# A change to a kernel

A Trainium2 kernel in raw Bass. Each change is traced through the code before it is run; then its result is given, and at the end why.

## The inputs

From the reference program:

~~~python
D_MODEL = 1024
BATCH = 1
SEQ = 256
DEPTH = 1
N_META = 16
CHUNK = 128
PAD_FRONT = CHUNK - N_META
D_MIX = D_MODEL
RET_HEADS = 4
RET_DK = D_MIX // 2 // RET_HEADS
RET_DV = D_MIX // 2 // RET_HEADS
MLSTM_HEADS = 4
MLSTM_DH = D_MIX // 2 // MLSTM_HEADS
CONV_K = 5
N_EXPERTS = 16
EC_CAPACITY = 2
D_FF = 128 * ((8 * D_MODEL // 3 + 127) // 128)
ROPE_BASE = 10000.0
EPS = 1e-6
NEG = -1e30
RET_QK = RET_HEADS * RET_DK
RET_V = RET_HEADS * RET_DV
ML_W = MLSTM_HEADS * MLSTM_DH
N_GATES = 4 * MLSTM_HEADS
PROJ_SIZES = (RET_QK, RET_QK, RET_V, RET_V, ML_W, ML_W, ML_W, ML_W, N_GATES)
PROJ_COLS = sum(PROJ_SIZES)
SPLIT_AT = tuple(int(s) for s in np.cumsum(PROJ_SIZES)[:-1])
DEPTH_2 = 2
N_EVEN = (DEPTH_2 + 1) // 2
N_ODD = DEPTH_2 // 2
NEG_INF = -1e30
Q_BLOCK = 128
FOX_WIDTH = D_MODEL // 2
FOX_HEAD_DIM = 64
FOX_HEADS = FOX_WIDTH // FOX_HEAD_DIM
SC_WIDTH = D_MODEL - FOX_WIDTH
SC_GROUPS = SC_WIDTH // 64
SC_K = 3
LRU_WIDTH = D_MODEL
LRU_BW = 256
RG_CONV_K = 4
def setup_inputs(seed=0):
    out = dict(first_inputs(seed))
    for name, value in second_inputs(seed + 1).items():
        if name != "x":
            out[name + "_2"] = value
    return out
def setup_inputs(seed=0):
    import zlib
    import numpy as np
    out = dict(_drawn_inputs(seed))
    spreads = {}
    factors = {'conv_b': 4.062,
     'g_mix_post_2': 2.719,
     'g_cross_pre_2': 3.533,
     'g_cross_post_2': 3.046,
     'g_ffn_pre_2': 2.792,
     'g_ffn_post_2': 4.259,
     'c_conv_b_2': 4.679,
     'c_b_a_2': 60.135,
     'c_b_i_2': 23.503}
    for name, (base, spread) in spreads.items():
        noise = np.random.default_rng([zlib.crc32(name.encode()), seed]).standard_normal(out[name].shape)
        drawn = base * np.exp(spread * noise) if base else spread * noise
        out[name] = jnp.asarray(drawn.astype(out[name].dtype))
    for name, factor in factors.items():
        out[name] = (out[name] * factor).astype(out[name].dtype)
    return out
~~~

## The kernel

This version passes the check below. Parts that the changes do not touch are left out, as marked.

~~~python
from contextlib import ExitStack
import numpy as np
import concourse.bass as bass
from concourse import mybir
P = 128
F32 = mybir.dt.float32
F32R = mybir.dt.float32r
U32 = mybir.dt.uint32
ALU = mybir.AluOpType
ACT = mybir.ActivationFunctionType
AX = mybir.AxisListType
D = 1024
# ... lines 13 to 19 left out
EXP = 16
CAP = 2 * T // EXP
DFF = 2816
FT = DFF // P
# ... lines 24 to 27 left out
SLOTS = 11
SLOT = KT * 256
CSLOTS = 5
CSLOT = 2 * SLOT
ESLOTS = 8
DOWN_END = [-(-DFF * (g + 1) // D) for g in range(ESLOTS)]
DOWN_SLOT = [(D * (j + 1) - 1) // DFF for j in range(FT)]
# ... lines 35 to 43 left out
VEC_AT = {}
for _tile, _rows in enumerate(VEC_ROWS):
# ... lines 46 to 51 left out
VEC_COUNT = [sum(n for _, n in rows) for rows in VEC_ROWS]
# ... lines 53 to 94 left out
def build(nc, t, out):
    with ExitStack() as ctx:
# ... lines 97 to 102 left out
        def S(name):
            if name not in sems:
                sems[name] = ctx.enter_context(nc.semaphore(name))
            return sems[name]
        bank = [ctx.enter_context(nc.psum_tensor(f"bank{i}", [P, 512], F32)) for i in range(8)]
        W = sb("weight_ring", SLOTS * SLOT)
# ... lines 109 to 124 left out
        def vec_cols(name, n):
            tile, at, _ = VEC_AT[name]
            return VC[:, tile * P + at:tile * P + at + n]
        cursor = [0]
        def z(cols, at=None):
# ... lines 130 to 158 left out
        mvT, moT, rkT, rqT, rvT, rgT = (z(H * T) for _ in range(6))
        rk_rq = Z[:, cursor[0] - 4 * H * T:cursor[0] - 2 * H * T]
        mv, rv = z(TT * 512), z(TT * 512)
        xtok = Z[:, cursor[0] - 2 * TT * 512:cursor[0]]
        DEC = z(H * TT * T)
        dist_fwd, dist_bwd = z(256 + T), z(256 + T)
        dist_both = Z[:, cursor[0] - 2 * (256 + T):cursor[0]]
        bar_fwd, bar_bwd = z(T), z(384)
        cosT, sinT = z(T), z(T)
        pick = z(8 * P)
        z(P)
        into = z(64)
        rows = [z(T) for _ in range(7)]
        assert cursor[0] <= ARENA, cursor[0]
        vrow = QKP[:, 0:256]
        xnorm = tiles(DEC[:, 0:TT * D], TT)
        mix_high_a = rounded("mixer_high_a", "weight_ring", CSLOTS * CSLOT, 7 * T)
        mix_high_b = rounded("mixer_high_b", "arena", 24816, T)
        mix_low = rounded("mixer_low", "arena", 0, KT * T)
        gw_split = rounded("gate_weights_split", "arena", 12000, KT * P)
        gw_high = gw_split.rearrange("p (t s g c) -> p t s g c", t=KT, s=2, g=2)[:, :, 0, :, 0:8]
        gw_low = gw_split.rearrange("p (t s g c) -> p t s g c", t=KT, s=2, g=2)[:, :, 1, :, 0:8]
        gw_raw = GW[:].rearrange("p (t g c) -> p t g c", t=KT, g=2)
        def mix_high(i):
            return mix_high_a[:, T * i:T * i + T] if i < 7 else mix_high_b
        def qk_tile(i):
            return (i + H) % (2 * H)
        li, lf, Bf, Bb, rowt, sf, Mr = rows
        zrow = Mr
        floors = tiles(QKP[:, 0:8 * T], 8)
        head_denom, head_square = SQ[:, 1632:1632 + T], SQ[:, 1632 + T:1632 + 2 * T]
        ret_squares = QKP[:, 0:H * T]
        sines = [cosT, sinT]
        unit_rows = nc.dram_tensor("unit_rows", (16, T), F32).ap()
        def stabs(n):
            if n < 3:
                return pick[:, T * n:T * n + T]
            return dist_both[:, T * (n - 3):T * (n - 2)] if n < 6 else sines[n - 6]
        def hm_rstd(h):
            return pick[:, T * h:T * h + T] if h < 3 else dist_both[:, 0:T]
        ret_rstd = QK[:, H * T:2 * H * T]
        HM = mvT
        RET = rvT
        kT2 = z(2 * KT * 256, 0)
        v2 = z(2 * 2 * D, 4096)
        kvw = z(2 * 2 * D, 8192)
        mm = z(2 * KT * 256, 12288)
        mem_gains = VC[:, 192:208]
        utok = z(TT * D, 16384)
        counts = z(TT * 2 * EXP, 19456)
        token_rows = z(TT * EXP * 2, 19552)
        choice_tables = z(21280 - 19456, 19456)
        STe = z(TT * MPAD, 21088)
        xs = z(KT * MPAD, 21280)
        th = z(P * HF, 21808)
        hidT = z(P * HF, 23216)
        iota_row = z(T, 24624)
        aff = z(TT * EXP, 24896)
        u2 = z(KT * T, 19456)
# ... lines 218 to 223 stand in the diff
        memtok = z(2 * D, 12288)
        mT = z(KT * 256, 14336)
        o = 21808
        logitsT, affW, picked, running, vals = (z(n, o + T * i) for i, n in enumerate((T, T, T, T, 40)))
        ys = SQ[:, 0:512]
        Se = SQ[:, 512:768]
        xs_tok = SQ[:, 768:1280]
        htok = hT[:, 0:2 * D]
        x2 = z(2 * D, 8192)
        GAIN = z(2 * D, 10240)
        YG = z(2 * D, 12288)
        x_high = rounded("input_high", "arena", 14336, 2 * D)
        x_low = rounded("input_low", "arena", 16384, 2 * D)
        y_low = rounded("mixed_low", "arena", 18432, 2 * D)
        y_high = rounded("mixed_high", "weight_ring", CSLOTS * CSLOT, 2 * D)
        ring = rounded("weights_ring", "weight_ring", 0, CSLOTS * CSLOT)
        WORK = 20480
        fq, fk, fv, fb = (z(1024, WORK + 1024 * i) for i in range(4))
        fox_rows = rounded("fox_rows", "arena", WORK + 4096, 384)
        fc = hT[:, 0:1024]
        cu = hT[:, 1024:1024 + 4 * 258]
        fox_e = [SQ[:, 0:384], SQ[:, 384:768]]
        fox_pt = [SQ[:, 768:1152], SQ[:, 1152:1536]]
        frow, frow2, frow3 = YG[:, 0:256], YG[:, 256:512], YG[:, 512:768]
        fpick = YG[:, 768:1792]
        fox_pick = rounded("fox_pick_high", "arena", 12288 + 768, 1024)
        fox_bar = SQ[:, 1536:1920]
        f_high, f_low = y_high[:, 0:64], y_high[:, 64:128]
        lgate, lu = z(2048, WORK), z(2048, WORK + 2048)
        lup = hT[:, 0:8 * 259]
        ta, ti, lr = YG, z(2048, 0), z(2048, 4096)
        xq = z(2048, WORK)
        att_e = [z(512, WORK + 2048), z(512, WORK + 2560)]
        att_pt = [z(512, WORK + 3072), z(512, WORK + 3584)]
        hid_high_a = rounded("hidden_high_a", "arena", WORK, 4096)
        hid_high_b = rounded("hidden_high_b", "arena", 0, 1536)
        hid_low_b = rounded("hidden_low_b", "hT", 0, 1536)
        fth = [SQ[:, 1152:1664], SQ[:, 1664:2176]]
        def hidden_high(k):
            return hid_high_a[:, 512 * k:512 * k + 512] if k < 8 else hid_high_b[:, 512 * (k - 8):512 * (k - 8) + 512]
        def hidden_low(k):
            if k < 4:
                return y_high[:, 512 * k:512 * k + 512]
            if k < 8:
                return y_low[:, 512 * (k - 4):512 * (k - 4) + 512]
            return hid_low_b[:, 512 * (k - 8):512 * (k - 8) + 512]
        A_CHUNKS = [("w_in", c) for c in (8, 9, 10, 11, 12, 13, 0, 1, 2, 3, 4, 5, 14, 15, 6, 7)]
        A_CHUNKS += [("w_out", c) for c in range(4)]
        NA = len(A_CHUNKS)
        AB_OUT = (2, 3, 0, 1)
        C_CHUNKS = [("ab", c) for c in (4, 5, 0, 1, 2, 3, 6, 8, 10, 7, 9, 11)]
        C_CHUNKS += [("ab_out", c) for c in AB_OUT]
        for L in range(2):
            if L == 1:
                C_CHUNKS += [("c_in", c) for c in (4, 5, 6, 7)] + [("c_gates", 0)] + [("c_in", c) for c in (0, 1, 2, 3)]
                C_CHUNKS += [("c_out", c) for c in range(4)]
            C_CHUNKS += [(f"xq{L}", c) for c in range(4)] + [(f"xo{L}", c) for c in range(4)]
            for c in range(FT // 2):
                C_CHUNKS += [(f"gate{L}", c), (f"up{L}", c)]
# ... lines 283 to 294 stand in the diff
                self.taken = {"act": 0, "dve": 0}
                self.last = {}
            def add(self, bank_no, taker):
                before = self.last.get(bank_no)
                self.entries.append((bank_no, taker, before))
                self.taken[taker] += 1
                self.last[bank_no] = (taker, self.taken[taker])
                return len(self.entries) - 1
        pj = Projections()
        A_FIRST = [pj.add(k % 4 if k < 24 else k % 2, "act") for k in range(32)]
        A_OUT = [pj.add(k % 4, "dve") for k in range(8)]
        JUNCTIONS = 7
        ACC = [0, 0, 0, 4, 0, 0, 4]
        GAINS = [("final_norm_g", None, "g_mix_pre_2", 0), ("g_mix_post_2", 0, "g_cross_pre_2", 0),
                 ("g_cross_post_2", 0, "g_ffn_pre_2", 0), ("g_ffn_post_2", 0, "g_mix_pre_2", 1),
                 ("g_mix_post_2", 1, "g_cross_pre_2", 1), ("g_cross_post_2", 1, "g_ffn_pre_2", 1),
                 ("g_ffn_post_2", 1, None, None)]
        def acc_bank(j, t, half):
            return bank[ACC[j] + 2 * t + half]
        def feature_bank(j, t, half):
            return bank[4 - ACC[j] + 2 * t + half]
        C = {}
        def in_projections(keys, takers, j, banks=None):
            pj.last.clear()
            for n, (key, taker) in enumerate(zip(keys, takers)):
                C[key] = pj.add(banks[n] if banks else 4 - ACC[j] + n if j and n < 2 else n % 4, taker)
        for L in range(2):
            if L == 0:
                in_projections([("ab", c) for _, c in C_CHUNKS[0:12]], ["act"] * 8 + ["dve", "act", "act", "dve"], 0)
            else:
                in_projections([("c_in", c) for c in (4, 5, 6, 7)] + [("c_gates", k) for k in (0, 4, 1, 5, 2, 6, 3, 7)]
                               + [("c_in", c) for c in (0, 1, 2, 3)], ["act"] * 16, 3, [0, 1, 2, 3] * 3 + [4, 5, 6, 7])
            in_projections([("xq", L, c) for c in range(4)], ["act"] * 4, 1 + 3 * L)
            in_projections([(name, L, c) for c in range(FT // 2) for name in ("gate", "up")], ["dve"] * FT, 2 + 3 * L)
        OUT_ENDS = {("ab_out", AB_OUT[-1]): 1, ("xo0", 3): 2, ("down0", FT // 2 - 1): 3,
                    ("c_out", 3): 4, ("xo1", 3): 5, ("down1", FT // 2 - 1): 6}
        TURNED = [("xq0", 0), ("xq0", 1), ("gate0", 0), ("up0", 0), ("c_in", 4), ("c_in", 5),
                  ("xq1", 0), ("xq1", 1), ("gate1", 0), ("up1", 0)]
        chunk_used = []
        outs_used = 0
        for name, c in C_CHUNKS:
            L = int(name[-1]) if name[-1].isdigit() else None
            if (name, c) in TURNED:
                chunk_used.append((S("turn_ready"), TURNED.index((name, c)) + 1))
                continue
            if name in ("ab", "c_in"):
                entry = C[name, c]
            elif name == "c_gates":
                entry = C["c_gates", 7]
            elif name[:-1] in ("xq", "gate", "up"):
                entry = C[name[:-1], L, c]
            elif (name, c) in OUT_ENDS:
                chunk_used.append((S("acc_ready"), 4 * OUT_ENDS[name, c] + 4))
                continue
            else:
                outs_used += 1
                chunk_used.append((S("out_used"), outs_used))
                continue
            chunk_used.append((S("proj_ready"), entry + 1))
        split_chunks = [k for k, (name, c) in enumerate(C_CHUNKS) if name != "c_gates"]
        split_index = {k: n for n, k in enumerate(split_chunks)}
        def raw_slot(k):
            return W[:, (k % CSLOTS) * CSLOT:(k % CSLOTS) * CSLOT + SLOT]
        def second_half(k):
            return W[:, (k % CSLOTS) * CSLOT + SLOT:(k % CSLOTS + 1) * CSLOT]
# ... lines 360 to 363 left out
        def chunk_landed(eng, k):
            s = k % CSLOTS
            eng.wait_ge(landed(s), 16 * (A_USES[s] + B_USES[s] + k // CSLOTS + 1))
# ... lines 367 to 372 left out
        def proj_ready(eng, k):
            eng.wait_ge(S("proj_ready"), k + 1)
# ... lines 375 to 377 left out
        def vec_row_load(eng, tile, name, n):
# ... lines 379 to 382 left out
            eng.dma_start(vrow[at:at + n, tile * P:(tile + 1) * P], flat.rearrange("(r f) -> r f", f=P))\
# ... lines 384 to 390 left out
        block = ctx.enter_context(nc.Block())
        @block.sync
        def _(sp):
            x, meta = t["x"][0], t["meta_tokens"]
            xt = tiles(xtok, TT)
            sp.dma_start(xt[META:P, 0, :], x[0:P - META, :]).then_inc(S("tokens_landed"), 16)
            sp.dma_start(xt[0:META, 0, :], meta).then_inc(S("tokens_landed"), 16)
            sp.dma_start(xt[0:META, 2, :], x[2 * P - META:SEQ, :]).then_inc(S("x_landed"), 16)
            w_in = t["w_in"][0].rearrange("(t p) n -> p t n", p=P)
            w_out = t["w_out"][0].rearrange("(t p) n -> p t n", p=P)
            def stab_load(n):
                r = 4 * (n % 2) + n // 2
                sp.dma_start(stabs(n), unit_rows[r:r + 1].to_broadcast([P, T]))                  .then_inc(S("stab_landed" if n < 3 else "late_stab_landed"), 16)
            for k, (name, c) in enumerate(A_CHUNKS):
                if k >= CSLOTS:
                    sp.wait_ge(S("proj_ready"), 2 * (k - CSLOTS + 1))
                src = w_in if name == "w_in" else w_out
                sp.dma_start(tiles(raw_slot(k), KT), src[:, :, 256 * c:256 * c + 256]).then_inc(landed(k % CSLOTS), 16)
                if k == 0:
                    for name, n in VEC_ROWS[0][6:]:
                        vec_row_load(sp, 0, name, n)
                    for name, n in VEC_ROWS[1]:
                        vec_row_load(sp, 1, name, n)
                if k == 12:
                    sp.wait_ge(S("stab_ready"), 1)
                    sp.dma_start(unit_rows[0:8], sf[0:8]).then_inc(S("rows_stored"), 16)
                if k == 13:
                    sp.wait_ge(S("rows_stored"), 16)
                    for n in range(3):
                        stab_load(n)
                    sp.wait_ge(S("floor_ready"), 1)
                    sp.dma_start(unit_rows[8:16], Mr[0:8]).then_inc(S("rows_stored"), 16)
                if k == 14:
                    sp.wait_ge(S("rows_stored"), 32)
                    sp.dma_start(QKP[:, 0:8 * T], unit_rows[8:16].rearrange("(a r) n -> a (r n)", a=1).to_broadcast([P, 8 * T]))                      .then_inc(S("rows_stored"), 16)
                if k == 15:
                    sp.wait_ge(S("pool_mixer"), H * TT)
                    sp.wait_ge(S("rot_out"), 2 * H)
                    for n in range(3, 8):
                        stab_load(n)
            sp.dma_start(tiles(RW[:], KT), t["w_router"][0].rearrange("(t p) n -> p t n", p=P))\
              .then_inc(S("router_w_landed"), 16)
            sp.wait_ge(S("gates_ready"), 1)
            sp.dma_start(tiles(GW[:, 0:64], KT), t["ab_w_in_2"][0].rearrange("(t p) n -> p t n", p=P)[:, :, 1536:1544])\
              .then_inc(S("fox_w_landed"), 16)
            def expert_slot(s):
                return W[:, s * DFF:(s + 1) * DFF]
            mem = t["mem_2"][0].rearrange("(i p) n -> p i n", p=P)
            def last_a_use(s):
                lo, hi = s * DFF // CSLOT, ((s + 1) * DFF - 1) // CSLOT
                return max(max(k for k in range(NA) if k % CSLOTS == a) for a in range(lo, min(hi, CSLOTS - 1) + 1)) + 1
            def pair_slot(g):
                return W[:, 2 * g * DFF:2 * (g + 1) * DFF]
            def rows_of(name, e):
                return t[name][0][e:e + 1].rearrange("a (p t) n -> p (a t n)", p=P)
            def first_gate_load(s):
# ... lines 447 to 452 stand in the diff
                sp.dma_start(kvw[:], src[:, 4 * D * q:4 * D * (q + 1)]).then_inc(S("kv_landed"), 16)
            def last_down_load():
                src = rows_of("w_down", EXP - 1)
                at = 2 * (PAIRS - 2) * DFF
                sp.dma_start(W[:, at:at + DFF], src[:, at:at + DFF]).then_inc(landed(PAIRS - 2), 16)
                sp.dma_start(W[:, at + DFF:at + 2 * DFF], src[:, at + DFF:at + 2 * DFF]).then_inc(landed(2 * (PAIRS - 2) + 1), 16)
                g = PAIRS - 1
                sp.wait_ge(S("up_used"), 8 * EXP)
                mid = (ESLOTS - 1) * DFF
                sp.dma_start(W[:, 2 * g * DFF:mid], src[:, 2 * g * DFF:mid]).then_inc(landed(g), 16)
                sp.dma_start(W[:, mid:LAST_ROWS], src[:, mid:LAST_ROWS]).then_inc(landed(ESLOTS - 1), 16)
                sp.dma_start(W[:, LAST_ROWS:FT * D], src[:, LAST_ROWS:FT * D]).then_inc(S("apart_landed"), 16)
            def next_kv_load(e, stage):
                blocks = kv_blocks_through(e, stage)
                if blocks % 8 == 0 and (e, stage) in KV_STAGES and blocks < KV_BLOCKS:
                    sp.wait_ge(S("kv_used"), blocks)
# ... lines 469 to 481 stand in the diff
            def ahead_load(first, end):
                sp.dma_start(ahead[:, (first - AHEAD_SLOT) * DFF:(end - AHEAD_SLOT) * DFF], rows_of("w_up", 0)[:, first * DFF:end * DFF])\
                  .then_inc(S("apart_landed"), 16)
            sp.wait_ge(S("proj_ready"), 2 * last_a_use(0))
            first_gate_load(0)
            sp.wait_ge(S("y_ready"), 2 * H)
            sp.dma_start(tiles(memtok, 2), mem).then_inc(S("tokens_landed"), 16)
            ahead_load(AHEAD_SLOT + 1, ESLOTS)
            for s in range(1, ESLOTS):
                sp.wait_ge(S("proj_ready"), 2 * last_a_use(s))
                first_gate_load(s)
            sp.wait_ge(S("norm_sum"), 1)
            ahead_load(AHEAD_SLOT, AHEAD_SLOT + 1)
            for s in range(2):
                sp.wait_ge(S("gate_used"), s + 1)
                sp.dma_start(expert_slot(s), rows_of("w_up", 0)[:, s * DFF:(s + 1) * DFF])\
                  .then_inc(S("half_landed") if s else landed(0), 16)
            sp.wait_ge(S("gate_used"), 4)
            pair_load("w_up", 0, 1)
            for g in range(PAIRS - 2, PAIRS):
                sp.wait_ge(S("gate_used"), 2 * g + 2)
                pair_load("w_down", 0, g)
            for g in range(PAIRS - 2):
                sp.wait_ge(S("up_used"), 2 * g + 2)
                pair_load("w_down", 0, g)
# ... lines 507 to 515 stand in the diff
                if name == "ab":
                    at = 256 * c if c < 6 else 8 + 256 * c
                    return t["ab_w_in_2"][0].rearrange("(t p) n -> p t n", p=P)[:, :, at:at + 256]
                if name == "c_in":
                    return t["c_w_in_2"][0].rearrange("(t p) n -> p t n", p=P)[:, :, col]
                if name in ("ab_out", "c_out"):
                    src = {"ab_out": "ab_w_out_2", "c_out": "c_w_out_2"}[name]
                    return t[src][0].rearrange("(j p) n -> p j n", p=P)[:, 2 * c:2 * c + 2, :]
                if name == "c_gates":
                    return t["c_w_a_2"][0].rearrange("b (k p) n -> p (b k) n", p=P)
                L, name = int(name[-1]), name[:-1]
                if name == "xq":
                    return t["w_xq_2"][L].rearrange("(t p) n -> p t n", p=P)[:, :, col]
                if name == "xo":
                    return t["w_xo_2"][L].rearrange("(j p) n -> p j n", p=P)[:, 2 * c:2 * c + 2, :]
                gu_w = t["w_ffn_gu_2"][L].rearrange("(t p) n -> p t n", p=P)
                if name == "gate":
                    return gu_w[:, :, col]
                if name == "up":
                    return gu_w[:, :, DFF + 256 * c:DFF + 256 * c + 256]
                return t["w_ffn_down_2"][L].rearrange("(j p) n -> p j n", p=P)[:, 2 * c:2 * c + 2, :]
            def gains_load(j):
                post, post_at, pre, pre_at = GAINS[j]
                row = t[post] if post_at is None else t[post][post_at]
                sp.dma_start(GAIN[:, 0:D], row.rearrange("(a d) -> a d", a=1).to_broadcast([P, D])).then_inc(S("gains_landed"), 16)
                if pre is not None:
                    sp.dma_start(GAIN[:, D:2 * D], t[pre][pre_at].rearrange("(a d) -> a d", a=1).to_broadcast([P, D]))\
                      .then_inc(S("gains_landed"), 16)
            gains_after = {c_index["ab", 6]: 1, c_index["xo0", 0]: 2, c_index["gate0", 4]: 3, c_index["c_gates", 0]: 4,
                           c_index["xo1", 0]: 5, c_index["gate1", 4]: 6}
            for k, (name, c) in enumerate(C_CHUNKS):
                if k < CSLOTS:
                    g = min(g for g in range(ESLOTS) if DOWN_END[g] * D >= (k + 1) * CSLOT)
                    sp.wait_ge(S("down_used"), 8 * EXP - 8 + g + 1)
                else:
                    sp.wait_ge(*chunk_used[k - CSLOTS])
                src = chunk_source(name, c)
                sp.dma_start(tiles(raw_slot(k), src.shape[1]), src).then_inc(landed(k % CSLOTS), 16)
                if k == 0:
                    sp.wait_ge(S("kv_used"), KV_BLOCKS)
                    gains_load(0)
                if name == "c_gates":
                    sp.dma_start(tiles(second_half(k), KT), t["c_w_i_2"][0].rearrange("b (k p) n -> p (b k) n", p=P))\
                      .then_inc(S("router_w_landed"), 16)
                if k == CSLOTS:
                    sp.wait_ge(S("feat_ready"), 4)
                    sp.dma_start(fox_bar, t["fox_bar"]).then_inc(S("fox_tables"), 16)
                    sp.dma_start(fpick, t["fox_pick"]).then_inc(S("fox_tables"), 16)
                if k in gains_after:
                    j = gains_after[k]
                    sp.wait_ge(S("xn_ready"), 4 * j)
                    gains_load(j)
            y = out[0].rearrange("(i p) n -> p i n", p=P)
            for i in range(2):
                for half in range(2):
                    sp.wait_ge(S("x_ready"), 4 * (JUNCTIONS - 1) + 2 * i + half + 1)
                    sp.dma_start(y[:, i, 512 * half:512 * half + 512], x2[:, D * i + 512 * half:D * i + 512 * half + 512])\
# ... lines 573 to 575 left out
        def _(pool):
            pool.wait_ge(landed(0), 16)
# ... lines 578 to 640 left out
        def _(pe):
# ... lines 642 to 661 left out
            for j, n in enumerate(VEC_COUNT):
# ... lines 663 to 704 left out
            def project_a(first, last_chunk):
                for n in range(2 * first, 2 * last_chunk):
                    project_tile(n)
            def stream_transposes(first, count):
                xt = tiles(xtok, TT)
                for i in range(first, first + count):
# ... lines 711 to 721 left out
            for part, end in ((0, 104), (1, 40)):
                for i in range(KT):
                    last = pe.matmul(bank[4][0:end, 0:T], gw[:, i, 0:end], mix_low[:, T * i:T * i + T] if part else mix_high(i),
# ... lines 725 to 811 left out
            def ret_scores(h):
# ... lines 813 to 815 left out
                elif h == 1:
# ... lines 817 to 858 left out
            def out_part(n, first, end):
                k = 16 + n // 2
                if n % 2 == 0 and first == H:
                    weights_a(k)
                if first == H:
# ... lines 864 to 866 left out
                for part in range(3):
                    for i in range(first, end):
                        if n == 0 and part != 1:
                            pe.wait_ge(S("mix_high" if part == 0 else "mix_low"), MIX_HEADS + (i - H if i >= H else i + H) + 1)
                        last = pe.matmul(bank[pj.entries[A_OUT[n]][0]][:, 0:T], (high, low, high)[part][:, i, c],
                                         mix_low[:, T * i:T * i + T] if part == 2 else mix_high(i),
                                         start=(first == H and part == 0 and i == H),
                                         stop=(first == 0 and part == 2 and i == H - 1))
                if first == 0:
# ... lines 876 to 957 left out
            kw3 = tiles(kvw, 2)
            def gather():
                for j in range(TT):
                    gather_tile(j)
            def gather_tile(j):
                for half in range(2):
                    last = pe.matmul(bank[6][MPAD * half:MPAD * half + MPAD, :], ste3[:, j, :],
                                     ut3[:, j, 512 * half:512 * half + 512], start=(j == 0), stop=(j == TT - 1),
                                     skip_group_check=True)
                if j == TT - 1:
                    last.then_inc(S("rows_ready"), 1)
            def row_slots(e):
                tr = token_rows.rearrange("p (j a) -> p j a", j=TT)
                for half in range(2):
                    for j in range(TT):
                        last = pe.matmul(bank[2 if e else 6][MPAD * half:MPAD * half + MPAD, SLOT_COLS], ste3[:, j, :], tr[:, j, 2 * e:2 * e + 2],
                                         start=(j == 0), stop=(j == TT - 1), skip_group_check=True)
                if e == 0:
                    last.then_inc(S("hidT_ready"), 1)
            def kv_block(n):
                piece, values, c = n // 8, n // 4 % 2, n % 4
                m3 = tiles(mm[:, 2048 * (piece // 4):2048 * (piece // 4) + 2048], KT)
                if n % 8 == 0:
                    pe.wait_ge(S("kv_landed"), 16 * (piece + 1))
                if n == 0:
                    pe.wait_ge(S("norm_out"), 8 * 2)
                else:
                    pe.wait_ge(S("kv_taken"), n)
                at = D * values + 256 * c
                for a in range(2):
                    for i in range(2):
                        m = m3[:, 2 * (piece % 4) + i, :]
                        if values:
                            w, x = m[:, P * a:P * a + P], kw3[:, i, at:at + 256]
                        else:
                            w, x = kw3[:, i, at + P * a:at + P * a + P], m
                        last = pe.matmul(bank[7][:, 256 * a:256 * a + 256], w, x, start=(i == 0), stop=(i == 1))
                last.then_inc(S("kv_used"), 1)
            def rows_to_features():
                for i in range(4):
                    last = pe.transpose(bank[7][:, P * i:P * i + P], xs_tok[:, P * i:P * i + P], ident[:])
                last.then_inc(S("xs_ready"), 1)
            def hidden(e, first_bank, sem, use):
                for s in range(ESLOTS):
                    if use == 2 and s % 4 == 1 and e:
                        if s == 1:
                            pe.wait_ge(S("kv_taken"), kv_blocks_through(e, "gate"))
                        scatter(e, s // 4)
                    if use == 1 and s == 2 and e == 0:
                        pe.wait_ge(S("xs_taken"), 2)
                    w = W[:, s * DFF:(s + 1) * DFF]
                    if e == 0 and use == 1:
                        pe.wait_ge(landed(s), 16 * (A_USES[s] + 1))
                    elif e == 0 and s >= AHEAD_SLOT:
                        if s == AHEAD_SLOT:
                            pe.wait_ge(S("apart_landed"), 32)
# ... lines 1014 to 1021 stand in the diff
                            last = pe.matmul(bank[first_bank + c][MPAD * half:MPAD * half + MPAD, 0:(hi - lo) * HF],
                                             xs3[:, s, :], w[:, lo:hi, HF * half:HF * half + HF],
                                             start=(s == 0), stop=(s == ESLOTS - 1), skip_group_check=True)
                    last.then_inc(S(sem), 1)
                    if use == 1 and s % 2 == 0 and kv_blocks(e, "gate"):
                        kv_block(kv_blocks(e, "gate")[s // 2])
            def scatter(e, t, first_bank=6):
                if t == 0:
                    pe.wait_ge(S("y_taken"), e)
                    pe.wait_ge(S("se_ready"), e)
                elif first_bank == 6:
                    pe.wait_ge(S("scatter_taken"), 4 * e - 2)
                for half in range(2):
                    r = MPAD * half
                    pe.matmul(bank[first_bank + half][:], Se[r:r + MPAD, P * t:P * t + P], ys[r:r + MPAD, :],
                              start=True, stop=True).then_inc(S("scatter_ready"), 1)
            def gather_first():
                pe.wait_ge(S("utok_taken"), 6)
                for j in range(TT):
                    pe.wait_ge(S("ste_ready"), j + 1)
                    gather_tile(j)
            for n in range(4):
                pe.matmul(bank[7][:, 0:P], ones[:], ones[:], start=True, stop=True)
            gather_first()
            for b in range(2):
                pe.wait_ge(S("rows_taken"), b + 1)
                for i in range(2):
                    last = pe.transpose(bank[7 - 2 * b][:, P * i:P * i + P], xs_tok[:, P * (2 * b + i):P * (2 * b + i) + P], ident[:])
                last.then_inc(S("xs_ready"), 1)
            pe.wait_ge(S("utok_taken"), 14)
            hid3 = th.rearrange("p (f j) -> p f j", j=HF)
            for e in range(EXP):
                pe.wait_ge(S("xs_taken"), e + 2 if e else 1)
                hidden(e, 0, "gate_used", 1)
                if e == 0:
                    pe.wait_ge(S("pool_steps"), 6)
                    row_slots(0)
                    pe.matmul(bank[7][:, 0:256], ones[:], mem_squares[:, 0:256], start=True, stop=True).then_inc(S("norm_sum"), 1)
                hidden(e, 3, "up_used", 2)
                pe.wait_ge(S("scatter_taken"), 4 * e)
                if e + 1 < EXP:
                    pe.wait_ge(S("ste_ready"), TT * (e + 2))
                    gather()
                pe.wait_ge(S("hid_ready"), 3 * e + 3)
                for j in range(HF):
                    if j == 8 and e + 1 < EXP:
                        row_slots(e + 1)
                    last = pe.transpose(bank[j // 4][:, P * (j % 4):P * (j % 4) + P], hid3[:, :, j], ident[:])
                    if j % 4 == 3 or j == HF - 1:
                        last.then_inc(S("hidT_ready"), 1)
                if e + 1 < EXP:
                    pe.wait_ge(S("rows_taken"), e + 3)
                    if e == 0:
# ... lines 1075 to 1084 stand in the diff
                        if DOWN_SLOT[j] == 2 * (PAIRS - 2) + 1:
                            pe.wait_ge(landed(DOWN_SLOT[j]), 32)
                        if DOWN_SLOT[j] == ESLOTS - 1:
                            pe.wait_ge(landed(ESLOTS - 1), 32)
                        if j == FT - 1:
                            pe.wait_ge(S("apart_landed"), 48)
                    at = P * (j % HF) + MPAD * (j // HF)
                    for half in range(2):
                        last = pe.matmul(bank[6][MPAD * half:MPAD * half + MPAD, :], hidT[:, at:at + MPAD],
                                         W[:, j * D + 512 * half:j * D + 512 * half + 512],
                                         start=(j == 0), stop=(j == FT - 1), skip_group_check=True)
                    if j + 1 in DOWN_END:
                        last.then_inc(S("down_used"), 1)
                    if j % 5 == 4 and kv_blocks(e, "down"):
                        if j == 4:
                            pe.wait_ge(S("xs_taken"), e + 3)
                        kv_block(kv_blocks(e, "down")[j // 5])
            for t in range(2):
                scatter(EXP, t, ACC[0] + 2 * t)
            for n in range(18):
                pe.matmul(bank[7][:, 0:P], ident[:], ident[:], start=True, stop=True)
            xh, xl = tiles(x_high, KT), tiles(x_low, KT)
            def to_features(j, t):
                for half in range(2):
                    pe.wait_ge(S("xn_ready"), 4 * j + 2 * t + half + 1)
                    for i in range(4):
                        at = D * t + 512 * half + P * i
                        last = pe.transpose(feature_bank(j, t, half)[:, P * i:P * i + P], YG[:, at:at + P], ident[:])
                    last.then_inc(S("feat_ready"), 1)
            def weights(key, kt, wait=True):
                k = c_index[key]
                n = split_index[k]
                if wait:
                    pe.wait_ge(S("weights_high"), NA + n + 1)
                    pe.wait_ge(S("weights_low"), NA + n + 1)
                return tiles(high_slot(k), kt), tiles(low_slot(k), kt)
            def three_passes(dst, parts, start, stop, check=False, inner=None, left_low=None, right_low=None):
                todo = [(wh, yh) for (wh, wl), (yh, yl) in parts] + [(wl, yh) for (wh, wl), (yh, yl) in parts] \
                    + [(wh, yl) for (wh, wl), (yh, yl) in parts]
                for n, (w, y) in enumerate(todo):
                    if left_low and n == len(parts):
                        pe.wait_ge(*left_low)
                    if right_low and n == 2 * len(parts):
                        pe.wait_ge(*right_low)
                    last = pe.matmul(dst, w, y, start=start and n == 0, stop=stop and n == len(todo) - 1, skip_group_check=check)
                    if n == 0 and inner is not None:
                        inner()
                return last
            def in_part(key, chunk, halves=(0, 1), inner=None):
                high, low = weights(chunk, KT, 0 in halves)
                entry = C[key]
                if 0 in halves:
                    pe_bank_free(pe, entry)
                for half in halves:
                    c = slice(P * half, P * half + P)
                    last = three_passes(bank[pj.entries[entry][0]][:, 256 * half:256 * half + 256],
                                        [((high[:, i, c], low[:, i, c]), (xh[:, i, :], xl[:, i, :])) for i in range(KT)], True, True, inner=inner)
                if 1 in halves:
# ... lines 1143 to 1171 left out
            def out_half(key, j, t, half, y, first=False, last=False, used=False, low_ready=None):
# ... lines 1173 to 1180 left out
                done = three_passes(acc_bank(j, t, half)[:], [((yh[:, jj, tok], yl[:, jj, tok]), (high[:, jj, c], low[:, jj, c]))
                                                              for jj in range(2)], first, last, True,
# ... lines 1183 to 1185 left out
                elif used:
# ... lines 1187 to 1203 left out
            for n, x in enumerate((xh, xl)):
# ... lines 1205 to 1211 left out
            def fox_scores(pair):
# ... lines 1213 to 1219 left out
                for n, (dst, r) in enumerate(heads):
# ... lines 1221 to 1279 left out
            out_pair(("ab_out", 2), 1, 0, mixed(2), first=True, low_ready=(S("value_low"), 1))
# ... lines 1281 to 1284 left out
            out_pair(("ab_out", 2), 1, 1, mixed(2), first=True, used=True)
# ... lines 1286 to 1294 left out
            def cross_attention(L):
# ... lines 1296 to 1357 left out
                out(0, 0, first=True)
                values(2)
                out(0, 1, first=True, used=True)
# ... lines 1361 to 1370 left out
            def ffn(L):
# ... lines 1372 to 1390 left out
                for c in range(n - 3):
                    out(c, 0, first=c == 0)
                    out(c, 1, first=c == 0, used=True)
# ... lines 1394 to 1431 left out
            for c, t in ((0, 0), (0, 1), (1, 0), (2, 0), (3, 0), (1, 1), (2, 1)):
                if t == 0:
                    pe.wait_ge(S("mixed_high"), 8 + c + 1)
                out_pair(("c_out", c), 4, t, mixed(c), first=c == 0, last=c == 3, used=t == 1, low_ready=(S("mixed_low"), 8 + c + 1))
# ... lines 1436 to 1441 left out
        def _(act):
# ... lines 1443 to 1460 left out
            def cast_a_to(end):
                while cast_a[0] < end:
                    k = cast_a[0]
                    act.wait_ge(landed(k % CSLOTS), 16 * (k // CSLOTS + 1))
# ... lines 1465 to 1524 left out
            def values(dst, first, count):
                d3 = tiles(dst, TT)
                for j in range(TT):
# ... lines 1528 to 1530 left out
                    act.activation(d3[0:ROWS[j], j, :], bank[first + j][0:ROWS[j], :], ACT.Copy).then_inc(S("values_taken"), 1)
            act.wait_ge(S("small_ready"), SMALL["pads"])
            mv_T, mo_T, rq_T, rk_T, rv_T, rg_T = (tiles(x, H) for x in (mvT, moT, rqT, rkT, rvT, rgT))
            for k in range(24):
                if k < 8:
                    take(k, qkp[:, k, PAD:PAD + T])
                elif k < 12:
# ... lines 1538 to 1622 left out
            def head_high(first):
                for n in range(first, first + H):
# ... lines 1625 to 1700 left out
            for e in range(EXP):
                exp_tanh_set()
                act.wait_ge(S("gate_used"), 8 * e + 8)
                for c, (lo, hi) in enumerate(HCHUNKS):
# ... lines 1705 to 1723 left out
                act.wait_ge(S("down_used"), 8 * e + 8)
# ... lines 1725 to 1779 left out
            def cast_weights_to(end):
                while casts[0] < len(split_chunks) and split_chunks[casts[0]] < end:
# ... lines 1782 to 1831 left out
            for n, c in enumerate((4, 5, 0, 1, 2, 3)):
# ... lines 1833 to 1848 left out
            for n in range(8):
# ... lines 1850 to 1864 left out
                elif n:
# ... lines 1866 to 1951 left out
            for k, c in enumerate((4, 5, 6, 7)):
# ... lines 1953 to 2017 left out
        def _(dve):
# ... lines 2019 to 2032 left out
            def split_a_to(end):
                while split_a[0] < end:
# ... lines 2035 to 2050 left out
            for j, n in enumerate(VEC_COUNT):
# ... lines 2052 to 2094 left out
            for i, chunks in enumerate((3, 4, 5, 5, 6, 6, 7, 8)):
# ... lines 2096 to 2306 left out
            for n, j in enumerate((2, 0, 1)):
# ... lines 2308 to 2350 left out
            for e in range(EXP):
                for n in kv_blocks(e, "gate"):
                    kv_add(n)
                for c, (lo, hi) in enumerate(HCHUNKS):
# ... lines 2355 to 2373 left out
                dve.wait_ge(S("up_used"), 8 * e + 8)
                dve.wait_ge(S("gu_ready"), 3 * e + 3)
                for c, (lo, hi) in enumerate(HCHUNKS):
# ... lines 2377 to 2382 left out
            def split_weights_to(end):
                while splits[0] < len(split_chunks) and split_chunks[splits[0]] < end:
# ... lines 2385 to 2490 left out
            dve.wait_ge(S("down_used"), 8 * EXP)
# ... lines 2492 to 2525 left out
            def att_normalise(n, spans):
# ... lines 2527 to 2529 left out
                for qi, v in enumerate(spans):
# ... lines 2531 to 2650 left out
            for k, c in enumerate((4, 5, 6, 7)):
# ... lines 2652 to 2722 left out
_INS = ["x", "meta_tokens", "mix_norm_g", "w_in", "b_gates", "conv_w", "conv_b", "ret_decay_logit", "ret_gn_g",
        "mlstm_gn_g", "w_out", "ffn_norm_g", "w_router", "w_gate", "w_up", "w_down", "final_norm_g", "mem_2",
# ... lines 2725 to 2741 left out
~~~

## The check

Each version is built for the chip and then run in the instruction-level simulator with its race detector on. The run must end, and the outputs must be finite and agree with the reference within bounds. A version can fail by a data race, a semaphore race, a deadlock, NaN or inf, wrong values, a read of memory that it has not written, or a refusal by the build. The simulator fills memory that was never written with NaN and refuses most reads of bytes that still belong to an earlier tile.

## Change 1, to the kernel above

~~~diff
--- before.py
+++ after.py
@@ -218,6 +218,8 @@
         rate_cols = stat[:, 6:9]
         SLOT_COLS = slice(384, 386)
         PAIRS = ESLOTS // 2
+        GROUPS = [(0, 3), (3, 6), (6, 8)]
+        GROUP_AT = {first: n for n, (first, _) in enumerate(GROUPS)}
         AHEAD_SLOT = ESLOTS // 2
         ahead = z((ESLOTS - AHEAD_SLOT) * DFF, 0)
         mem_squares = z(KT * 256, 12288)
@@ -283,12 +285,12 @@
             C_CHUNKS += [(f"down{L}", c) for c in range(FT // 2)]
         c_index = {key: k for k, key in enumerate(C_CHUNKS)}
         A_USES = [len([k for k in range(NA) if k % CSLOTS == s]) for s in range(SLOTS)]
-        B_USES = [(3 * EXP - (s >= PAIRS - 2) if s < PAIRS else 1) if s < ESLOTS else 0 for s in range(SLOTS)]
+        B_USES = [3 * EXP, 3 * EXP, 3 * EXP - 1, 3] + [1 if s < ESLOTS else 0 for s in range(PAIRS, SLOTS)]
         LAST_ROWS = (FT - 1) * D
         def landed(s):
             return S(f"ring_landed{s}")
         def pair_landed(eng, e, g, use):
-            eng.wait_ge(landed(g), 16 * (A_USES[g] + 3 * e + use - (g >= PAIRS - 2)))
+            eng.wait_ge(landed(g), 16 * (A_USES[g] + (3 * e + use - (g >= PAIRS - 2) if g < PAIRS - 1 else 2 + (e == EXP - 1))))
         class Projections:
             def __init__(self):
                 self.entries = []
@@ -447,6 +449,9 @@
                 sp.dma_start(expert_slot(s), rows_of("w_gate", 0)[:, s * DFF:(s + 1) * DFF]).then_inc(landed(s), 16)
             def pair_load(name, e, g):
                 sp.dma_start(pair_slot(g), rows_of(name, e)[:, 2 * g * DFF:2 * (g + 1) * DFF]).then_inc(landed(g), 16)
+            def group_load(name, e, n):
+                first, end = GROUPS[n]
+                sp.dma_start(W[:, first * DFF:end * DFF], rows_of(name, e)[:, first * DFF:end * DFF]).then_inc(landed(n), 16)
             def kv_load(piece):
                 L, q = piece // 4, piece % 4
                 src = t["w_xkv_2"][L:L + 1].rearrange("a (p t) n -> p (a t n)", p=P)
@@ -469,13 +474,18 @@
                     kv_load(blocks // 8)
             def rest_of_expert(e):
                 next_kv_load(e - 1, "down")
-                for g in range(PAIRS):
-                    sp.wait_ge(S("gate_used"), 8 * e + 2 * g + 2)
-                    pair_load("w_up", e, g)
+                for n, (_, end) in enumerate(GROUPS):
+                    sp.wait_ge(S("gate_used"), 8 * e + end)
+                    group_load("w_up", e, n)
                 next_kv_load(e, "gate")
+                if e < EXP - 1:
+                    for n, (_, end) in enumerate(GROUPS):
+                        sp.wait_ge(S("up_used"), 8 * e + end)
+                        group_load("w_down", e, n)
+                    return
                 for g in range(PAIRS):
                     sp.wait_ge(S("up_used"), 8 * e + 2 * g + 2)
-                    if e == EXP - 1 and g == PAIRS - 2:
+                    if g == PAIRS - 2:
                         last_down_load()
                         break
                     pair_load("w_down", e, g)
@@ -507,9 +517,9 @@
             sp.wait_ge(S("up_used"), ESLOTS)
             kv_load(0)
             for e in range(1, EXP):
-                for g in range(PAIRS):
-                    sp.wait_ge(S("down_used"), 8 * e - 8 + 2 * g + 2)
-                    pair_load("w_gate", e, g)
+                for n, (_, end) in enumerate(GROUPS):
+                    sp.wait_ge(S("down_used"), 8 * e - 8 + end)
+                    group_load("w_gate", e, n)
                 rest_of_expert(e)
             def chunk_source(name, c):
                 col = slice(256 * c, 256 * c + 256)
@@ -1014,8 +1024,10 @@
                         w = ahead[:, (s - AHEAD_SLOT) * DFF:(s - AHEAD_SLOT + 1) * DFF]
                     elif e == 0 and s == 1:
                         pe.wait_ge(S("half_landed"), 16)
-                    elif s % 2 == 0:
+                    elif e == 0 and s % 2 == 0:
                         pair_landed(pe, e, s // 2, use)
+                    elif e and s in GROUP_AT:
+                        pair_landed(pe, e, GROUP_AT[s], use)
                     w = w.rearrange("p (f j) -> p f j", j=FT)
                     for c, (lo, hi) in enumerate(HCHUNKS):
                         for half in range(2):
@@ -1075,10 +1087,11 @@
                         pe.wait_ge(S("norm_rstd"), 1)
                     rows_to_features()
                 pairs = 0
+                down_starts = [0, 2, 4, 6] if e in (0, EXP - 1) else [first for first, _ in GROUPS]
                 for j in range(FT):
                     if j < HF and j % 4 == 0:
                         pe.wait_ge(S("hidT_taken"), 3 * e + j // 4 + 1)
-                    while pairs <= DOWN_SLOT[j] // 2:
+                    while pairs < len(down_starts) and down_starts[pairs] <= DOWN_SLOT[j]:
                         pair_landed(pe, e, pairs, 3)
                         pairs += 1
                     if e == EXP - 1:
~~~

### Trace

1. The hunks in order.
 - New `GROUPS = [(0, 3), (3, 6), (6, 8)]` and `GROUP_AT = {0: 0, 3: 1, 6: 2}`.
 - `B_USES` and `pair_landed` get new counts for `landed(0)` to `landed(3)`.
 - New `group_load` moves two or three `DFF`-wide slots of `W` and increments `landed(n)`.
 - `rest_of_expert` loads `w_up` by groups. It loads `w_down` by groups for e < 15, and by pairs plus `last_down_load` for e = 15.
 - The SP loop loads `w_gate` by groups for e ≥ 1.
 - PE `hidden` waits per pair at e = 0, and at s = 0, 3, 6 for e ≥ 1.
 - The PE down loop waits by `down_starts`, which is pairs for e = 0 and 15, groups otherwise.

2. Do the totals match `B_USES`? In units of 16, after A:
 - Expert 0 gives `landed(0)` gate slot 0, up slot 0 and down pair 0, so 3. `landed(1)` gets gate slot 1, up pair 1 and down pair 1, so 3. `landed(2)` gets gate slot 2 and down pair 2, so 2. `landed(3)` gets gate slot 3 and down pair 3, so 2.
 - Experts 1 to 14 add 3 each to `landed(0..2)` and nothing to `landed(3)`.
 - Expert 15 adds gate and up groups plus pairs 0 and 1 and, on `landed(2)`, the slot 4 load of `last_down_load`, so 3 each. `last_down_load` adds 1 to `landed(3)`.
 - Totals are 48, 48, 47, 3, equal to `3 * EXP, 3 * EXP, 3 * EXP - 1, 3`. The list has 4 + 7 = 11 entries. `chunk_landed` indexes only slots 0 to 4, and `landed(4)` has one B use, so the counts agree.

3. Are the thresholds of `pair_landed` right?
 - e = 0: up s = 0 needs 2 on `landed(0)`, s = 2 needs 2 on `landed(1)`. Down needs 3, 3, 3 - 1 = 2, and 2 for g = 3. All match step 2.
 - e = 1: gate needs 4, 4, 3, the values after one group each. Up needs 5, 5, 4; down 6, 6, 5.
 - e = 15: gate 46, 46, 45; up 47, 47, 46; down 48, 48, 47 and `2 + (e == EXP - 1)` = 3. Every threshold equals the count of its own load.

4. Does the `hidden` chain still cover every slot? At e = 0, use 2, s = 0 and 2 take `elif e == 0 and s % 2 == 0`, s = 1 takes `half_landed`, s = 3 is inside pair 1, and s ≥ 4 reads `ahead`. At e ≥ 1, s = 0, 3, 6 wait and 1, 2, 4, 5, 7 are inside an already awaited group. Nothing is read unawaited.

5. Does the down loop cover rows crossing a boundary? `DOWN_SLOT[j]` is the slot of row j's last element. Row j = 8 ends at 9215, and 9215 // 2816 = 3, so group 1 is awaited before it. Row 16 ends at 17407, slot 6, so group 2 is awaited. `pairs < len(down_starts)` ends the while. For e = 15 the starts 0, 2, 4, 6 match four pair waits. Closed by those lines.

6. Can a group load overwrite live weights? `group_load("w_up", e, n)` follows `gate_used` ≥ 8e + end, so slots below end are consumed. Middle `w_down` follows `up_used` ≥ 8e + end. Gate e = 1 group 0 follows `down_used` ≥ 3. `DOWN_END[2]` = ceil(8448/1024) = 9, so rows 0 to 8 are done, covering slots 0 to 2. Group 1 at 6 uses `DOWN_END[5]` = 17, elements to 17408 beyond 16896. The last group waits for 8. No overwrite here.

7. Could expert 0's pair loads still be in flight on a semaphore when group loads begin? Gate e = 1 group 1 increments `landed(1)`; PE awaited pair 1 before reading slot 3, and `down_used` ≥ 6 comes later. Group 2 needs `down_used` ≥ 8, after the pair 2 wait. The increments are ordered.

8. Same question for the middle experts: up group n needs `gate_used` 8e + end, after PE's wait at the group's first slot. Down group n needs `up_used` 8e + end, after the same wait in the up pass. The next gate group needs `down_used` 8e + end, after the down wait. One load at a time per semaphore.

9. Expert 15 mixes groups and pairs on the same names, e = 15, `up_used` base 120.
 - Pair 0 on `landed(0)` needs 122. Up group 0 was awaited at s = 0, so it is ordered.
 - Pair 1 on `landed(1)` needs 124, signalled after s = 3. Up group 1 was awaited at s = 3, so it is ordered.
 - At g = 2 SP passes `sp.wait_ge(S("up_used"), 8 * e + 2 * g + 2)` = 126, signalled after s = 5. `last_down_load` then issues `.then_inc(landed(PAIRS - 2), 16)`, on `landed(2)`.
 - The earlier load on `landed(2)` is up group 2, slots 6 and 7. PE awaits it at s = 6: `pair_landed(pe, 15, 2, 2)`, threshold 16 * (A + 46). The wait stands after the 126th `up_used`.
 So is up group 2 known to have landed when SP issues the second load?

10. SP issued up group 2 after `gate_used` 128. Its printed waits since then are `up_used` 122, 124, 126, and a possible `kv_used` wait in `next_kv_load`. The `up_used` values come from s = 0 to 5, which depend on `landed(0)` and `landed(1)` only. The K/V blocks through "gate" precede gate slot 7's completion or follow gate slots, and do not depend on this load. No line makes SP learn by then that slots 6 and 7 landed. The bytes of the two DMAs differ (slots 4 and 6-7), but both add to `landed(2)`.

11. Consequence: the count before is 16 * (A + 45). With both in flight, 16 increments from a mix of the two meet PE's wait for 16 * (A + 46) while part of slots 6 and 7 is still old gate weights. The Trainium skill, in the DMA page, says that two DMAs in flight sharing one semaphore let a wait pass early, since up to 16 engines finish independently, and that placing both on the same queue is not a substitute for a wait. Before the change, `landed(2)` carried the slot 4-5 up load, awaited at s = 4, before 126 could be reached. The regrouping moved that wait to s = 6.

12. `last_down_load`'s other names: `landed(3)` was last incremented in expert 0 and awaited there; `landed(5)` and `landed(7)` have one earlier gate increment, awaited at e = 0; `apart_landed` has two earlier increments, awaited at e = 0, s = 4. The slot 6 write waits for `up_used` 128, so it is ordered.

13. Forecast. Counts, thresholds and overwrites hold for experts 0 to 14, and no cycle appears. In expert 15 the down load of slots 4-5 increments `landed(2)` unordered with PE's s = 6 wait for the up group on `landed(2)`. That lack of order is present on every schedule, while stale data needs unlucky timing. A semaphore race should be reported first.

Verdict before the run: it fails with a semaphore race (chance of passing: 4 in 100).

### Result

The version failed with a semaphore race.

~~~text
SemaphoreRace: SP (I-450) increments semaphore 109:ring_landed2 from 800 to 816 and is not ordered after PE (I-5674)'s wait for it >= 800, which can be met by SP (I-444) (incremented it to 800) and also by this update: on hardware the wait may pass after either.
~~~

## Trying a fix

Steps 9 to 11 found this. I-450 is the slot 4 load in `last_down_load`; I-444, counted to 800, is expert 15's `w_up` group 2, awaited by I-5674. A repair needs another semaphore here; `landed(6)` keeps the early issue, its only increment being long awaited.

~~~diff
--- before.py
+++ after.py
@@ -286,5 +286,6 @@
         c_index = {key: k for k, key in enumerate(C_CHUNKS)}
         A_USES = [len([k for k in range(NA) if k % CSLOTS == s]) for s in range(SLOTS)]
-        B_USES = [3 * EXP, 3 * EXP, 3 * EXP - 1, 3] + [1 if s < ESLOTS else 0 for s in range(PAIRS, SLOTS)]
+        B_USES = [3 * EXP, 3 * EXP, 3 * EXP - 2, 3] + [1 if s < ESLOTS else 0 for s in range(PAIRS, SLOTS)]
+        B_USES[ESLOTS - 2] += 1
         LAST_ROWS = (FT - 1) * D
         def landed(s):
@@ -460,5 +461,5 @@
                 src = rows_of("w_down", EXP - 1)
                 at = 2 * (PAIRS - 2) * DFF
-                sp.dma_start(W[:, at:at + DFF], src[:, at:at + DFF]).then_inc(landed(PAIRS - 2), 16)
+                sp.dma_start(W[:, at:at + DFF], src[:, at:at + DFF]).then_inc(landed(ESLOTS - 2), 16)
                 sp.dma_start(W[:, at + DFF:at + 2 * DFF], src[:, at + DFF:at + 2 * DFF]).then_inc(landed(2 * (PAIRS - 2) + 1), 16)
                 g = PAIRS - 1
@@ -1093,7 +1094,10 @@
                         pe.wait_ge(S("hidT_taken"), 3 * e + j // 4 + 1)
                     while pairs < len(down_starts) and down_starts[pairs] <= DOWN_SLOT[j]:
-                        pair_landed(pe, e, pairs, 3)
+                        if e < EXP - 1 or pairs != PAIRS - 2:
+                            pair_landed(pe, e, pairs, 3)
                         pairs += 1
                     if e == EXP - 1:
+                        if DOWN_SLOT[j] == 2 * (PAIRS - 2):
+                            pe.wait_ge(landed(ESLOTS - 2), 32)
                         if DOWN_SLOT[j] == 2 * (PAIRS - 2) + 1:
                             pe.wait_ge(landed(DOWN_SLOT[j]), 32)
~~~

`landed(2)` now ends at A + 46 uses, so `B_USES[2]` drops to 46 and the C chunks stay aligned. `landed(6)` rises from 16 to 32, awaited before row 11, the first row of slot 4. Its first increment was awaited in expert 0, so the second is ordered. PE skips only the pair wait that would now deadlock. The main risk is a left-out user of either count, or a fault hidden behind this one. Chance of passing: 90 in 100.

The patched version passed the check.

The run confirms that the group loads pass once slot 4's load counts on `landed(6)`; it was not run on a chip. The patch cures the fault and gives up no overlap or grouping. "A repair needs another semaphore here" is false: an SP wait for `up_used` 127, posted after s = 6, would also order the increment, with a later issue. No printed line reads the raised `B_USES[6]`, so that hunk is unproven.

## Why change 1 failed

For a wait for at least a count, an increment that it did not count but that can also meet it must be ordered after the wait, or after the increments that it counted. The message says that the wait may pass after either increment, and the Trainium skill's DMA page gives the ground: the engines of a DMA finish independently. Before the change, `landed(2)` carried up pair 2, awaited at s = 4. A chip could be harmed: PE could multiply slots 6 and 7 while old gate weights remain. Wrong values there: not run.

The trace in hindsight. The forecast was right. Step 9 decided it, with step 10 showing that SP has not learned of the landing when it issues the second load; with `A_USES[2]` = 4, step 11's starting count is 784.

Step 10 is false in "which depend on `landed(0)` and `landed(1)` only": `scatter` at s = 1 and s = 5 also brings waits on `kv_taken`, `y_taken`, `se_ready` and `scatter_taken`. No printed line makes these follow the load of slots 6 and 7, so the finding stands. Its K/V claim leans partly on the left-out `KV_STAGES` and `kv_blocks` lines.

Two smaller slips change nothing in the finding. Step 1 says that `landed(0)` to `landed(3)` get new counts, but the old `B_USES` already gave 48, 48 and 47 for the first three, and `pair_landed` is unchanged for g < 3; of the four, `landed(3)` alone changes, from 47 to 3. Step 13 says that the down load of slots 4-5 increments `landed(2)`, but `last_down_load` puts only slot 4 on `landed(2)` and slot 5 on `landed(5)`.

The patched version, which keeps the grouping, settles in the simulator the doubts on coverage, overwrites and the remaining counts in steps 3 to 8.

To carry over. When loads are regrouped over existing semaphores, check for each increment, especially in a last iteration that keeps the old grouping, that it is ordered after the consumer's wait for the earlier loads on that same semaphore, or after the increments that this wait counts. Matching totals and disjoint bytes do not show this.
